# A change to a kernel

A Trainium2 kernel in raw Bass. Each change is traced through the code before it is run; then its result is given, and at the end why.

## The inputs

From the reference program:

~~~python
D_MODEL = 1024
BATCH = 1
SEQ = 1024
DEPTH = 2
DEC_BATCH = 8
DEC_SEQ = 1
PAST_LEN = 4096
PAGE_SIZE = 128
HEAD_DIM = 64
ROT_DIM = HEAD_DIM // 4
ROPE_THETA = 500000.0
DILATED_GROUPS = ((128, 1), (512, 4), (2048, 16))
N_GROUPS_A = len(DILATED_GROUPS)
N_HEADS_A = D_MODEL // HEAD_DIM
N_HEADS_B = D_MODEL // HEAD_DIM
N_KV_HEADS_B = 2
GQA_B = N_HEADS_B // N_KV_HEADS_B
WINDOW_B = 128
BLOCK_B = 128
D_FF = 2816
CONV_W = 3
N_MIXERS = 2
N_LAYERS_A = (DEPTH + 1) // 2
N_LAYERS_B = DEPTH // 2
ALPHA = (2.0 * DEPTH) ** 0.25
BETA = (8.0 * DEPTH) ** -0.25
LN_EPS = 1e-5
NEG_INF = -1e30
SCALE = 1.0 / math.sqrt(HEAD_DIM)
kernel_name = "hybrid_dilated_swa_sink_convffn_step"
~~~

The reference program's inputs, by name, type and shape:

~~~text
x_prompt: float32 [1, 1024, 1024]
x_sample: float32 [8, 1, 1024]
cache_a1: float32 [1, 8, 2, 128, 16, 64]
cache_a2: float32 [1, 8, 2, 512, 16, 64]
cache_a3: float32 [1, 8, 2, 2048, 16, 64]
cache_b: float32 [1, 8, 2, 128, 2, 64]
state_ffn: float32 [2, 8, 2, 2816]
w_qkv_a: float32 [1, 1024, 9216]
w_o_a: float32 [1, 1024, 1024]
w_qkv_b: float32 [1, 1024, 1280]
b_qkv_b: float32 [1, 1280]
sinks_b: float32 [1, 16]
w_o_b: float32 [1, 1024, 1024]
b_o_b: float32 [1, 1024]
w_up: float32 [2, 1024, 5632]
conv_w: float32 [2, 3, 2816]
conv_b: float32 [2, 2816]
w_down: float32 [2, 2816, 1024]
ln_g: float32 [2, 2, 1024]
ln_b: float32 [2, 2, 1024]
~~~

## The kernel

This version passes the check below. Parts that the changes do not touch are left out, as marked.

~~~python
import math
from contextlib import ExitStack
import numpy as np
import concourse.bass as bass
from concourse import mybir
F32 = mybir.dt.float32
F32R = mybir.dt.float32r
ALU = mybir.AluOpType
ACT = mybir.ActivationFunctionType
AX_X = mybir.AxisListType.X
P = 128
D = 1024
SEQ = 1024
NS = 8
T = SEQ + NS
# ... lines 16 to 26 left out
DFF = 2816
ALPHA = (2.0 * 2) ** 0.25
LN_EPS = 1e-5
SCALE = 1.0 / math.sqrt(HD)
BIG = 1e30
KT = D // P
PAIRS = NH // 2
QT = SEQ // P
FT = DFF // P
CHUNKS = ((0, 352), (352, 352), (704, T - 704))
NCH = len(CHUNKS)
CW = 352
KEYS = 128
def f32(ap):
    return ap.bitcast(F32)
# ... lines 42 to 63 left out
    pe.matmul(out, w_hi, x_hi, start=first, stop=False)
    pe.matmul(out, w_hi, x_lo, start=False, stop=False)
    return pe.matmul(out, w_lo, x_hi, start=False, stop=last)
# ... lines 67 to 107 left out
def mixer_a(nc, x_hi, x_lo, raw_ring, rows, dram, s_roll, s_stored):
    ctx = ExitStack()
    sems = []
    with ctx:
# ... lines 112 to 115 left out
        def sem(name):
            return semaphore(nc, "a_" + name, sems)
# ... lines 118 to 378 left out
        def _(act):
# ... lines 380 to 398 left out
            def exponentials(u):
                i, s = divmod(u, SUPER)
                q, g = pair_group(i)
                for j in range(2):
                    w0 = first_key(u, j)
                    for h in range(2):
                        c = g * 16 + h * 8 + 2 * s + j
                        need(act, s_masked, 4 * u + 2 * j + h + 1)
                        act.activation(sp[:, u % 2, j, h, w0:], sp[:, u % 2, j, h, w0:], ACT.Exp,
                                       bias=st[:, q % 2, c:c + 1], scale=-1.0,
# ... lines 409 to 438 left out
            def evacuate(i1, c):
# ... lines 440 to 448 left out
                bank = gb[(9 * i1 + c) % 2]
# ... lines 450 to 459 left out
            def body(u, i, s):
# ... lines 461 to 485 left out
                if u == NU - 3:
                    for half in range(2):
                        act.wait_ge(s_dmin, half + 1)
                        act.activation(probs[:, half, :], probs[:, half, :], ACT.Exp, scale=-1.0,
                                       bias=nmx[:, half:half + 1], accum_out=den[:, half:half + 1]).then_inc(s_dexp, 1)
# ... lines 491 to 558 left out
        def _(dve):
# ... lines 560 to 588 left out
            def factors(q):
# ... lines 590 to 604 left out
                dve.tensor_tensor(f_lo[:, :, :], fw[:, :, :], f32(f_hi[:, :, :]), ALU.subtract).then_inc(s_f, 1)
            def replicate_stats(w):
# ... lines 607 to 616 left out
                dve.tensor_tensor(copies2[w], cols[:, 32:48].unsqueeze(2).broadcast_to((P, 16, 16)),
                                  only2.unsqueeze(1).broadcast_to((P, 16, 16)), ALU.mult).then_inc(s_rep, 1)
            def merge_tile(q, j):
# ... lines 620 to 624 left out
                dve.tensor_tensor(fbm[:, :, :], x_bank[:, 0:NG * P].rearrange("p (g t) -> p g t", g=NG),
                                  o[:, p % 2, :, j * P:(j + 1) * P], ALU.mult).then_inc(s_fbm, 1)
                need(dve, s_fbm, k + 1)
                dve.tensor_reduce(o[:, p % 2, 0, j * P:(j + 1) * P], fbm[:, :, :].rearrange("p g t -> p t g"),
                                  op=ALU.add, axis=AX_X).then_inc(s_fbr, 1)
            def mask_scores(u):
# ... lines 631 to 633 left out
                for j in range(2):
                    w0 = first_key(u, j)
                    for h in range(2):
# ... lines 637 to 639 left out
                        dve.tensor_tensor_reduce(out=sp[:, u % 2, j, h, w0:],
                                                 in0=s_bank[h][:, 2 * P * j + w0:2 * P * (j + 1)], in1=mk,
                                                 scale=1.0, scalar=3.0e38, op0=ALU.add, op1=ALU.min,
                                                 accum_out=st[:, q % 2, c:c + 1]).then_inc(s_masked, 1)
            def turn(i1, r):
# ... lines 645 to 650 left out
                dve.tensor_tensor(rot[:, 0:width], rot[:, 0:width], sin[:, off:off + width], ALU.mult).then_inc(s_t1, 1)
# ... lines 652 to 687 left out
            def add_keys(i):
# ... lines 689 to 695 left out
                else:
                    dve.tensor_tensor(cols, cols, key_cols, ALU.add).then_inc(s_kadd, 1)
# ... lines 698 to 705 left out
            def normalise(half):
# ... lines 707 to 709 left out
                dve.tensor_scalar(probs[:, half, :], probs[:, half, :], den[:, col], None, ALU.mult).then_inc(s_dnorm, 1)
# ... lines 711 to 752 left out
            dve.tensor_tensor(ot, pv_bank[:, 0:PAIRS * NS].rearrange("p (m s) -> p m s", m=PAIRS), ot2,
                              ALU.add).then_inc(s_dot, 1)
        @block.tensor
        def _(pe):
# ... lines 757 to 924 left out
            def spread_own():
                pe.wait_ge(s_dn, 1)
                pe.wait_ge(s_pt, 2 * NU)
                for half in range(2):
                    for g in range(NG):
                        dst = pt_bank[1][:, g * PAIRS * NS:(g + 1) * PAIRS * NS].rearrange("p (m s) -> p m s", s=NS)
                        last = pe.matmul(dst[:, :, 4 * half:4 * half + 4], sel_h, dn[:, half, g], start=True, stop=True)
                last.then_inc(s_dfin, 1)
            def gather_heads(half, part):
                pe.wait_ge(s_dom, half + 1)
                dst = pv_bank[:, 0:PAIRS * NS].rearrange("p (m s) -> p m s", s=NS)
# ... lines 936 to 957 left out
FFN_BLOCKS = UP_BLOCKS + KT * len(DOWN_PIECES)
N_BLOCKS = NCH * (KT + FFN_BLOCKS)
N_STAGES = 2 * NCH
# ... lines 961 to 964 left out
ROWS_AT = NCH * KT + UP_BLOCKS + 4
def trunk_slots(layer):
    slots = [("o", c, m, 0) for c in range(NCH) for m in range(KT)]
    for c in range(NCH):
        slots += [(kind, c, m, j) for m in range(FT) for j, kind in enumerate("gu")]
        slots += [("d", c, m, j) for m in range(KT) for j in range(len(DOWN_PIECES))]
    if layer == 0:
        slots += [("p", 0, i, 0) for i in range(len(AHEAD))]
    return slots
def stage_of(kind, c):
    return c if kind == "o" else NCH + c
def stage_end(stage):
    return KT * (stage + 1) if stage < NCH else NCH * KT + FFN_BLOCKS * (stage - NCH + 1)
NORM = [("mean", 0, 0), ("center", 0, 0), ("square", 0, 0)]
NORM += [x for k in (1, 2, 3) for x in (("center", k, k), ("square", k, k), ("add", k, k + 1))]
NORM += [("fold", 0, 5), ("var", 0, 6), ("dev", 0, 6), ("inverse", 0, 6)]
NORM += [x for k in range(4) for x in (("scale", k, 7 + k), ("high", k, 7 + k), ("affine", k, 8 + k), ("low", k, 9 + k))]
# ... lines 982 to 987 stand in the diff
        return end + 2 + (10 if stage == 2 else 0)
    if stage == 0:
        return end + 2 + at + (1 if what == "var" else 0)
    if what == "affine":
        at += 0.5
    return (26, 66)[stage - 1] + int(2 * at) if stage < NCH else end + 2 + int(2 * at)
def norm_steps(b):
    for stage in range(N_STAGES - 1):
        for what, k, at in NORM:
            if norm_block(stage, what, at) == b:
                yield stage, what, k
def mixer_b_constants(rows):
    views, at = {}, 0
    for name, size in (("cos", T), ("sin", T), ("mask", 2 * P), ("ident", P), ("nsink", NH), ("bias", 2 + PAIRS)):
# ... lines 1002 to 1004 left out
def trunk(nc, x_hi, x_lo, banks, ring, rows, o_first, s_stored, dram, layer):
    ctx = ExitStack()
    sems = []
    final = layer == 1
# ... lines 1009 to 1013 left out
    with ctx:
        def sb(name, shape, dt=F32):
            return ctx.enter_context(nc.sbuf_tensor(f"t{layer}_" + name, shape, dt))
        def sem(name):
            return semaphore(nc, f"t{layer}_" + name, sems)
        g_bank, u_bank, z_bank, mean_bank, var_bank = banks[0:2], banks[2:4], banks[4:6], banks[6], banks[7]
# ... lines 1020 to 1025 left out
        rstd, mean_w = rows[:, a:a + CW], rows[:, a + CW:a + CW + P]
        sq2 = sb("sq2", [P, 2, CW])
        sq = sb("sq", [P, 2, CW])
        sums = sb("sums", [P, CW])
        sums2 = sb("sums2", [P, 2, CW])
        gbuf = sb("gbuf", [P, 2, CW + 2])
        acc = sb("acc", [P, 3, CW])
        hist = sb("hist", [P, FT, 2])
        gtail = sb("gtail", [P, FT, 2 + NS])
        state = sb("state", [P, FT, 2, NS])
        taps = sb("taps", [P, FT, 4])
        ln = sb("ln", [P, 2, 2, KT])
        bias = sb("bias", [P, KT])
        eps = sb("eps", [P, 1])
        s_const, s_bias, s_ohi, s_olo, s_set, s_next = (sem(x) for x in ("const", "bias", "ohi", "olo", "set", "next"))
        o_in = [sem(f"o_in{i}") for i in range(4)]
        w_in = [sem(f"w_in{i}") for i in range(RING)]
        s_whi, s_blk = sem("whi"), sem("blk")
        s_wlo = [sem("wlo_pool"), sem("wlo_dve")]
        s_first = sem("wlo_first")
        s_ze, s_zx, s_z, s_add, s_rows = (sem(x) for x in ("ze", "zx", "z", "add", "rows"))
        s_gev, s_hist, s_save, s_cv, s_conv, s_silu, s_mul, s_hhi, s_hlo = (
# ... lines 1048 to 1053 stand in the diff
            return parts[0][:, m, 0:n] if m < KT else parts[1][:, m - KT, 0:n]
        def prepared(parity):
            return len(range(parity, max(ready, 1), 2))
        def lowered(b):
            return b // 2 + 1 - prepared(b % 2)
        def arrived(b):
            return b // RING + 1 - (1 if b % RING < loaded else 0)
        def z_index(kind, c, m):
            return KT * stage_of(kind, c) + m
        def out_bank(kind, c, m):
            return banks[z_index(kind, c, m) % 6] if kind == "o" else z_bank[m % 2]
        def before_in_bank(kind, c, m):
            return z_index(kind, c, m) - (6 if kind == "o" else 2)
        def block_of(kind, c, m, j):
            if kind == "o":
                return KT * c + m
            base = NCH * KT + FFN_BLOCKS * c
# ... lines 1071 to 1092 left out
        def squared(stage, k, n):
            buf = (acc, sq2)[k - 2] if stage == N_STAGES - 1 and k > 1 else sq
            return buf[:, 0:2, 0:n]
        def two(ap, k, n):
            return ap[:, 2 * k:2 * k + 2, 0:n]
# ... lines 1098 to 1100 left out
        def _(sp):
# ... lines 1102 to 1126 left out
            if biased:
                sp.dma_start(bias[:, :], dram["bias_o"]).then_inc(s_bias, 16)
            for b in range(1, n_blocks):
# ... lines 1130 to 1132 left out
                if b == 3:
                    for dst, name in ((state[:, :, :, :], "state"), (taps[:, :, :], "taps"), (ln[:, :, :, :], "ln")):
                        sp.dma_start(dst, dram[name][layer]).then_inc(s_const, 16)
# ... lines 1136 to 1138 left out
                if stored(stage_of("d", c - 1)) and kind == "g" and m == 14:
# ... lines 1140 to 1142 left out
                    sp.dma_start(dram["yT"].rearrange("(m p) t -> p m t", p=P)[:, :, off:off + n],
                                 z[(NCH + store_y) % 2][:, :, 0:n]).then_inc(s_out, 16)
            if not final:
                views = mixer_b_constants(rows)
                sp.wait_ge(s_blk, N_BLOCKS)
# ... lines 1148 to 1152 left out
            if final:
                off, n = CHUNKS[NCH - 1]
                for k in range(KT // 2):
                    need(sp, s_y, KT * (N_STAGES - 1) + k + 1)
                    need(sp, s_yodd, k + 1)
                    sp.dma_start(two(dram["yT"].rearrange("(m p) t -> p m t", p=P)[:, :, off:off + n], k, n),
                                 two(z[(N_STAGES - 1) % 2], k, n)).then_inc(s_out, 16)
# ... lines 1160 to 1163 left out
        def _(act):
            def split(b):
# ... lines 1166 to 1168 left out
                act.copy(w_hi[:, b % RING, cols], raw[:, b % RING, cols]).then_inc(s_whi, 1)
            def split_o(c, q):
                src, hi, _ = o_part(c, q)
                need(act, o_in[q], 16 * c)
                act.copy(hi, src).then_inc(s_ohi, 1)
            def add_bias(b, c, m):
                n = CHUNKS[c][1]
                need(act, s_blk, b)
                act.activation(out_bank("o", c, m)[:, 0:n], out_bank("o", c, m)[:, 0:n], ACT.Identity,
                               bias=bias[:, m:m + 1]).then_inc(s_ze, 1)
# ... lines 1179 to 1182 left out
            def high_h(c, m):
                n = CHUNKS[c][1]
                act.wait_ge(s_mul, unit(c, m) + 1)
                act.copy(hidden(h_hi, m, n), acc[:, unit(c, m) % 3, 0:n]).then_inc(s_hhi, 1)
            def gate_rows(b, c, m):
                n = CHUNKS[c][1]
                act.wait_ge(s_blk, b)
                need(act, s_conv, unit(c, m) - 1)
                need(act, s_save, unit(c, m) - 1)
                act.copy(gbuf[:, m % 2, 2:2 + n], g_bank[m % 2][:, 0:n]).then_inc(s_gev, 1)
            def squares(stage, k):
                n, zz = CHUNKS[stage % NCH][1], z[stage % 2]
                act.wait_ge(s_zc, 4 * stage + k + 1)
                if k == 0:
                    need(act, s_red, 4 * stage)
                    need(act, s_var, stage)
                    act.activation(sums2[:, :, 0:n], two(zz, k, n), ACT.Square).then_inc(s_sq, 1)
                else:
# ... lines 1201 to 1207 stand in the diff
                need(act, s_norm, 4 * stage)
                act.activation(rstd[:, 0:n], var_bank[:, 0:n], ACT.Sqrt, bias=eps[:, 0:1]).then_inc(s_sd, 1)
            def high_x(stage, k):
                (off, n), part = CHUNKS[stage % NCH], stage // NCH
                act.wait_ge(s_norm, 4 * stage + k + 1)
                for m in (2 * k, 2 * k + 1):
                    if stored(stage) and stage == N_STAGES - 1 and m % 2:
                        continue
                    if stored(stage):
                        act.activation(z[stage % 2][:, m, 0:n], z[stage % 2][:, m, 0:n], ACT.Identity,
                                       scale=ln[:, part, 0, m:m + 1], bias=ln[:, part, 1, m:m + 1]).then_inc(s_y, 1)
                    else:
                        act.activation(x_hi[:, m, off:off + n], z[stage % 2][:, m, 0:n], ACT.Identity,
                                       scale=ln[:, part, 0, m:m + 1], bias=ln[:, part, 1, m:m + 1]).then_inc(s_xhi, 1)
            def norm(stage, what, k):
                if what == "square":
                    squares(stage, k)
                if what == "dev":
                    deviation(stage)
                if what == "high":
                    high_x(stage, k)
# ... lines 1229 to 1235 left out
            for b in range(n_blocks):
# ... lines 1237 to 1241 left out
                if kind == "o" and m == 6 and c + 1 < NCH:
                    for q in range(4):
                        split_o(c + 1, q)
                if kind == "g" and m > 1:
                    high_h(c, m - 2)
                if kind == "u":
                    gate_rows(b, c, m)
                    if m > 0:
                        silu(c, m - 1)
                if kind == "d" and m == 0 and j == 0:
                    silu(c, FT - 1)
                    high_h(c, FT - 2)
                if kind == "d" and m == 0 and j == 1:
                    high_h(c, FT - 1)
                if b == 8:
# ... lines 1257 to 1263 stand in the diff
            pool.memset(hist[:, :, :], 0.0).then_inc(s_set, 1)
            pool.memset(mean_w, 1.0 / D).then_inc(s_set, 1)
            pool.memset(eps[:, :], LN_EPS).then_inc(s_set, 1)
            def split(b):
                cols = slice(0, pieces(b) * P)
                pool.wait_ge(s_whi, b + 1 - ready)
                pool.tensor_tensor(w_lo[:, b % RING, cols], raw[:, b % RING, cols],
                                   f32(w_hi[:, b % RING, cols]), ALU.subtract).then_inc(s_wlo[0], 1)
            def add_z(kind, c, m):
                if m == 0:
                    return
                stage = stage_of(kind, c)
                zi, n, zp = z_index(kind, c, m), CHUNKS[c][1], stage % 2
                pool.wait_ge(s_z, zi + 1)
                if m == 1:
                    need(pool, s_mean, stage)
                else:
                    pool.wait_ge(s_add, 7 * stage + m - 1)
                first = z[zp][:, 0, 0:n] if m == 1 else sums[:, 0:n]
                pool.tensor_tensor(sums[:, 0:n], first, z[zp][:, m, 0:n], ALU.add).then_inc(s_add, 1)
            def low_h(c, m):
                n = CHUNKS[c][1]
                pool.wait_ge(s_hhi, unit(c, m) + 1)
                pool.tensor_tensor(hidden(h_lo, m, n), acc[:, unit(c, m) % 3, 0:n], f32(hidden(h_hi, m, n)),
                                   ALU.subtract).then_inc(s_hlo, 1)
            def norm(stage, what, k):
                n, zp, part = CHUNKS[stage % NCH][1], stage % 2, stage // NCH
                if what == "affine" and stored(stage) and stage == N_STAGES - 1:
                    m = 2 * k + 1
                    pool.wait_ge(s_norm, 4 * stage + k + 1)
                    pool.tensor_scalar(z[zp][:, m, 0:n], z[zp][:, m, 0:n], ln[:, part, 0, m:m + 1],
                                       ln[:, part, 1, m:m + 1], ALU.mult, ALU.add).then_inc(s_yodd, 1)
                if what == "affine" and not stored(stage):
                    for m in (2 * k, 2 * k + 1):
                        pool.wait_ge(s_xhi, KT * stage + m + 1)
                        pool.tensor_scalar(z[zp][:, m, 0:n], z[zp][:, m, 0:n], ln[:, part, 0, m:m + 1],
                                           ln[:, part, 1, m:m + 1], ALU.mult, ALU.add).then_inc(s_y, 1)
            for b in range(n_blocks):
# ... lines 1302 to 1312 left out
                if kind == "g":
                    if c == 0 and m == 0:
                        pool.wait_ge(s_set, 1)
                    if c > 0:
                        pool.wait_ge(s_save, unit(c - 1, m) + 1)
                    need(pool, s_conv, unit(c, m) - 1)
                    pool.tensor_copy(gbuf[:, m % 2, 0:2], hist[:, m, :]).then_inc(s_hist, 1)
                if kind == "u":
                    n = CHUNKS[c][1]
                    pool.wait_ge(s_gev, unit(c, m) + 1)
                    pool.wait_ge(s_hist, unit(c, m) + 1)
                    if c < NCH - 1:
                        pool.tensor_copy(hist[:, m, :], gbuf[:, m % 2, n:n + 2]).then_inc(s_save, 1)
                    else:
                        pool.tensor_copy(gtail[:, m, :], gbuf[:, m % 2, n - NS:n + 2]).then_inc(s_save, 1)
                if kind == "d" and m == 0 and j == 1:
                    low_h(c, FT - 1)
                if b == 8:
                    pool.wait_ge(s_const, 48)
# ... lines 1332 to 1339 stand in the diff
            def split(b):
                cols = slice(0, pieces(b) * P)
                dve.wait_ge(s_whi, b + 1 - ready)
                dve.tensor_tensor(w_lo[:, b % RING, cols], raw[:, b % RING, cols],
                                  f32(w_hi[:, b % RING, cols]), ALU.subtract).then_inc(s_wlo[1] if b % 2 else s_first, 1)
            def split_o(c, q):
                src, hi, lo = o_part(c, q)
                dve.wait_ge(s_ohi, 4 * (c - staged) + q + 1)
                dve.tensor_tensor(lo, src, f32(hi), ALU.subtract).then_inc(s_olo, 1)
            def residual(kind, c, m):
                zi, (off, n) = z_index(kind, c, m), CHUNKS[c]
                stage = stage_of(kind, c)
                dst = z[stage % 2][:, m, 0:n]
                if m % 2 == 0 and stage >= 2:
                    if stored(stage - 2):
                        dve.wait_ge(s_out, 16 * (stage - 2 - NCH + 1))
                    else:
                        dve.wait_ge(s_ln, 4 * (stage - 2) + m // 2 + 1)
                bank = out_bank(kind, c, m)[:, 0:n]
                if biased and kind == "o":
                    dve.wait_ge(s_ze, zi + 1)
                else:
                    dve.wait_ge(s_blk, block_of(kind, c, m, 2) + 1)
                dve.scalar_tensor_tensor(out=bank, in0=f32(x_hi[:, m, off:off + n]), scalar=ALPHA,
                                         in1=bank, op0=ALU.mult, op1=ALU.add).then_inc(s_zx, 1)
                dve.wait_ge(s_zx, zi + 1)
                dve.scalar_tensor_tensor(out=dst, in0=f32(x_lo[:, m, off:off + n]), scalar=ALPHA,
                                         in1=bank, op0=ALU.mult, op1=ALU.add).then_inc(s_z, 1)
# ... lines 1368 to 1372 left out
            def convolve(c, m):
# ... lines 1374 to 1380 left out
                if c == NCH - 1:
                    ins = dve.scalar_tensor_tensor(out=acc[:, unit(c, m) % 3, k:n], in0=gbuf[:, mp, 2 + k:2 + n], scalar=tap(m, 2),
                                                   in1=state[:, m, 0, :], op0=ALU.mult, op1=ALU.add)
                chain(c, m, 0, ins)
                ins = dve.scalar_tensor_tensor(out=a, in0=gbuf[:, mp, 1:1 + k], scalar=tap(m, 1), in1=a,
                                               op0=ALU.mult, op1=ALU.add)
                chain(c, m, 1, ins)
                dve.scalar_tensor_tensor(out=a, in0=gbuf[:, mp, 2:2 + k], scalar=tap(m, 2), in1=a,
                                         op0=ALU.mult, op1=ALU.add).then_inc(s_conv, 1)
            def gate(b, c, m):
                n, a = CHUNKS[c][1], acc[:, unit(c, m) % 3, :]
                dve.wait_ge(s_blk, b)
                dve.wait_ge(s_silu, unit(c, m) + 1)
                dve.tensor_tensor(a[:, 0:n], a[:, 0:n], u_bank[m % 2][:, 0:n], ALU.mult).then_inc(s_mul, 1)
            def center(stage, k):
                n = CHUNKS[stage % NCH][1]
                zz = two(z[stage % 2], k, n)
                dve.wait_ge(s_mean, stage + 1)
                dve.tensor_tensor(zz, zz, mean_bank[:, 0:n].unsqueeze(1).broadcast_to((P, 2, n)),
                                  ALU.subtract).then_inc(s_zc, 1)
            def add_squares(stage, k):
# ... lines 1402 to 1408 stand in the diff
                dve.tensor_tensor(sums2[:, 0, 0:n], sums2[:, 0, 0:n], sums2[:, 1, 0:n], ALU.add).then_inc(s_red, 1)
            def inverse(stage):
                n = CHUNKS[stage % NCH][1]
                dve.wait_ge(s_sd, stage + 1)
                dve.reciprocal(rstd[:, 0:n], rstd[:, 0:n]).then_inc(s_rstd, 1)
            def scale(stage, k):
# ... lines 1415 to 1420 stand in the diff
                off, n = CHUNKS[stage % NCH]
                dve.wait_ge(s_y, KT * stage + 2 * k + 2)
                dve.tensor_tensor(two(x_lo[:, :, off:off + n], k, n), two(z[stage % 2], k, n),
                                  f32(two(x_hi[:, :, off:off + n], k, n)), ALU.subtract).then_inc(s_ln, 1)
            def norm(stage, what, k):
                if what == "center":
                    center(stage, k)
                if what == "add":
                    add_squares(stage, k)
                if what == "fold":
                    fold_squares(stage)
                if what == "inverse":
                    inverse(stage)
                if what == "scale":
                    scale(stage, k)
                if what == "low" and not stored(stage):
                    low_x(stage, k)
            def sample_rows():
                taps_of = lambda i: taps[:, :, i].unsqueeze(2).broadcast_to((P, FT, NS))
                old, new = state[:, :, 0, :], state[:, :, 1, :]
                dve.tensor_tensor(old, old, taps_of(0), ALU.mult).then_inc(s_rows, 1)
                dve.wait_ge(s_rows, 1)
                dve.tensor_tensor(old, old, taps_of(3), ALU.add)
                dve.tensor_tensor(new, new, taps_of(1), ALU.mult).then_inc(s_rows, 1)
                dve.wait_ge(s_rows, 2)
                dve.tensor_tensor(old, old, new, ALU.add).then_inc(s_rows, 1)
# ... lines 1447 to 1452 left out
            for b in range(n_blocks):
# ... lines 1454 to 1456 left out
                if kind == "o" and m == 6 and c + 1 < NCH:
                    for q in range(4):
                        split_o(c + 1, q)
                if kind == "u":
                    convolve(c, m)
                    if m > 0:
                        gate(b - 1, c, m - 1)
                if kind == "d" and m == 0 and j == 0:
                    gate(b, c, FT - 1)
                if b == 8:
                    dve.wait_ge(s_const, 48)
                if b == ROWS_AT:
                    sample_rows()
                for stage, what, k in norm_steps(b):
# ... lines 1471 to 1479 stand in the diff
            def keep_busy(n):
                for _ in range(n):
                    pe.matmul(var_bank[:, 0:CW], x_hi[:, 0, 0:P], x_hi[:, 1, 0:CW], start=True, stop=True)
            if not staged:
                keep_busy(12)
            def operands(b):
                kind, c, m, j = slots[b]
                off, n = CHUNKS[c]
                if kind == "o":
                    if m == 0 and c > 0:
                        pe.wait_ge(s_olo, 4 * (c - staged) + 4)
                    need(pe, s_z, before_in_bank(kind, c, m) + 1)
                    return out_bank(kind, c, m), h_hi[c % 2][:, 0:KT, 0:n], h_lo[c % 2][:, 0:KT, 0:n]
                if kind == "g":
# ... lines 1494 to 1496 left out
                    if c == 0 and m < 2:
                        pe.wait_ge(s_z, NCH * KT - 6 + m + 1)
                    return g_bank[m % 2], x_hi[:, :, off:off + n], x_lo[:, :, off:off + n]
                if kind == "u":
                    need(pe, s_mul, unit(c, m) - 1)
                    if c == 0 and m < 2:
                        pe.wait_ge(s_z, NCH * KT - 4 + m + 1)
                    return u_bank[m % 2], x_hi[:, :, off:off + n], x_lo[:, :, off:off + n]
                k0, nk = KT * j, DOWN_PIECES[j]
                if m == 0:
                    pe.wait_ge(s_hlo, FT * c + k0 + nk)
# ... lines 1508 to 1511 left out
            def multiply(b):
                kind, c, m, j = slots[b]
                n, nk, wp = CHUNKS[c][1], pieces(b), b % RING
                first, last_block = kind != "d" or j == 0, kind != "d" or j == 2
# ... lines 1516 to 1525 left out
                last.then_inc(s_blk, 1)
            def project_ahead(b):
                i, wp = slots[b][2], b % RING
                pe.wait_ge(s_wlo[b % 2], lowered(b))
                for c in range(2):
                    off, n = CHUNKS[c]
                    if i == 2:
                        pe.wait_ge(s_z, N_STAGES * KT - 1 + c)
                    for kt in range(KT):
                        cols = slice(kt * P, (kt + 1) * P)
                        last = product(pe, banks[2 * i + c][:, 0:n], w_hi[:, wp, cols], w_lo[:, wp, cols],
                                       x_hi[:, kt, off:off + n], x_lo[:, kt, off:off + n], kt == 0, kt == KT - 1)
                        if (i, c, kt) == MEAN_AT:
                            norm(N_STAGES - 1, "mean")
                        if (i, c, kt) == VAR_AT:
                            norm(N_STAGES - 1, "var")
                last.then_inc(s_blk, 1)
            def norm(stage, what):
                n = CHUNKS[stage % NCH][1]
                if what == "mean":
                    if stage == 0:
                        pe.wait_ge(s_set, 3)
                    pe.wait_ge(s_add, 7 * (stage + 1))
                    need(pe, s_zc, 4 * stage)
                    pe.matmul(mean_bank[:, 0:n], mean_w, sums[:, 0:n], start=True, stop=True).then_inc(s_mean, 1)
                if what == "var":
# ... lines 1552 to 1566 stand in the diff
    with ctx:
        def sb(name, shape, dt=F32):
            return ctx.enter_context(nc.sbuf_tensor("b_" + name, shape, dt))
        def sem(name):
            return semaphore(nc, "b_" + name, sems)
        raw, w_hi, w_lo = ring
        views = mixer_b_constants(rows)
        cos, sin, mask, ident, nsink, bias = (views[name] for name in ("cos", "sin", "mask", "ident", "nsink", "bias"))
        o = sb("o", [P, 2, SEQ - CW])
        ot = sb("d_ot", [P, PAIRS, NS])
        o_hi, o_lo = o_first
        k_hi = sb("k_hi", [P, SEQ], F32R)
# ... lines 1579 to 1623 left out
        (s_scores, s_masked, s_min, s_shift, s_probs, s_es, s_den, s_rden, s_normed, s_ptr, s_pt, s_pv,
         s_oev) = (sem(x) for x in ("scores", "masked", "min", "shift", "probs", "es", "den", "rden",
# ... lines 1626 to 1628 left out
        (s_dcon, s_dk, s_dvs, s_dz, s_dkey, s_dmin, s_dexp, s_des, s_dstep, s_dnorm, s_dtr, s_dpts, s_dn, s_dval, s_dom,
         s_dfin, s_dot) = (sem("d_" + x) for x in ("con", "k", "vs", "z", "key", "min", "exp", "es", "step", "norm", "tr", "pts",
# ... lines 1631 to 1682 left out
        def _(sp_e):
# ... lines 1684 to 1702 left out
            for dst, src in ((vb, dram["cache_b"][:, 1].rearrange("b k f -> k b f")), (diag, dram["diag1"]),
                             (sel_h, dram["sel_h"]), (own[:, :, :], dram["own"]), (own_x[:, :, :, :], dram["own_x"]),
                             (sink[:, :], dram["sink_rows"])):
                sp_e.dma_start(dst, src).then_inc(s_dcon, 16)
# ... lines 1707 to 1731 left out
        def _(act):
            def split(b):
                act.wait_ge(w_in[slot(b)], 16 * ((b - 3) // 2 + 1))
                act.wait_ge(s_gemm, b - 1 if b < 5 else 3 * (b - 3))
                act.copy(w_hi[:, slot(b)], raw[:, slot(b)]).then_inc(s_whi, 1)
            def prepare(b):
                act.wait_ge(w_in[1], 16 * (3 + RING - b))
                act.wait_ge(s_gemm, (LEAD + 3 * (PAIRS - 2), LEAD + 3 * (PAIRS - 3), 1)[b])
                act.copy(w_hi[:, b], raw[:, 1]).then_inc(s_whi, 1)
            def evacuate_v(ch):
# ... lines 1742 to 1745 left out
                act.activation(vt[:, off:off + width], src[:, 0:width], ACT.Identity, bias=bias[:, AHEAD[V]:AHEAD[V] + 1]).then_inc(s_vt, 1)
            def evacuate(r):
# ... lines 1748 to 1753 left out
                act.activation(ev[:, r % 2, 0:width], src[:, 0:width], ACT.Identity, bias=bias[:, b:b + 1],
                               scale=1.0 if is_key(r) else -SCALE).then_inc(s_evac, 1)
            def high(r):
# ... lines 1757 to 1766 left out
                act.copy(place(r, k_hi, q_hi), qp[:, r % 2, 0:n]).then_inc(s_rhi, 1)
            def turned_probs(s):
                for i in range(2):
# ... lines 1770 to 1772 left out
                    act.copy(pt[s % 2][:, i, c0:], pt_bank[i][:, c0:]).then_inc(s_pt, 1)
# ... lines 1774 to 1785 left out
            def exponentials(s):
                need(act, s_min, s + 1)
                for i in range(2):
                    w0 = first_key(s, i)
                    for h in range(2):
                        act.activation(sp[:, s % 3, i, h, w0:], sp[:, s % 3, i, h, w0:], ACT.Exp,
                                       bias=nm[:, s % 3, i, h:h + 1], scale=-1.0,
# ... lines 1793 to 1810 left out
            act.copy(v[:, 0:4].rearrange("p a b c -> p (a b c)"), v_bank[0][:, :]).then_inc(s_vev, 1)
            for r in (7, 8):
                high(r)
            def body(s):
# ... lines 1815 to 1823 left out
                if s < NSTEP:
                    exponentials(s)
                    if s == 0:
                        act.wait_ge(s_vtr, 2)
                        act.copy(v[:, 4:8].rearrange("p a b c -> p (a b c)"), v_bank[1][:, :]).then_inc(s_vev, 1)
# ... lines 1829 to 1832 left out
                if s == NSTEP - 2:
                    act.wait_ge(s_dmin, 1)
                    for half in range(2):
                        act.activation(probs[:, half, 1:], gemm_bank[:, half * kc + 1:(half + 1) * kc], ACT.Exp, scale=-1.0,
                                       bias=nmx[:, half:half + 1], accum_out=dden[:, half:half + 1]).then_inc(s_dexp, 1)
                    act.activation(des, dts, ACT.Exp).then_inc(s_des, 1)
                if s == NSTEP:
                    act.wait_ge(s_dtr, 1)
                    act.copy(pts, gemm_bank[:, 0:2 * P].rearrange("p (h c) -> p h c", h=2)).then_inc(s_dpts, 1)
            steps(body)
        @block.gpsimd
        def _(pool):
            def split(b):
                need(pool, s_whi, b - 2)
                need(pool, s_wlo, b - 3)
                pool.tensor_tensor(w_lo[:, slot(b)], raw[:, slot(b)], f32(w_hi[:, slot(b)]), ALU.subtract).then_inc(s_wlo, 1)
            def prepare(b):
                pool.wait_ge(s_whi, NBLK - 3 + RING - b)
                pool.tensor_tensor(w_lo[:, b], raw[:, 1], f32(w_hi[:, b]), ALU.subtract).then_inc(s_wlo, 1)
            def rotate(r):
                off, width, n = tokens(r)
                need(pool, s_evac, r + 1)
                pool.tensor_tensor(t2[:, 0:width], ev[:, r % 2, 0:width], cos[:, off:off + width],
                                   ALU.mult).then_inc(s_t2, 1)
# ... lines 1857 to 1860 left out
                pool.tensor_tensor(qp[:, r % 2, 0:width], rot[:, 0:width], t2[:, 0:width], ALU.add).then_inc(s_qp, 1)
            def cosine(r):
# ... lines 1863 to 1867 left out
                pool.tensor_tensor(qp[:, r % 2, 0:width], ev[:, r % 2, 0:width], cos[:, off:off + width],
                                   ALU.mult).then_inc(s_t2, 1)
            def low(r):
# ... lines 1871 to 1873 left out
                pool.tensor_tensor(place(r, k_lo, q_lo), qp[:, r % 2, 0:n], f32(place(r, k_hi, q_hi)),
                                   ALU.subtract).then_inc(s_rlo, 1)
# ... lines 1876 to 1894 left out
        def _(dve):
            swap = [i ^ (ROT // 2) if i < ROT else i for i in range(32)]
            def split(b):
                need(dve, s_whi, b - 2)
                dve.tensor_tensor(w_lo[:, slot(b)], raw[:, slot(b)], f32(w_hi[:, slot(b)]), ALU.subtract).then_inc(s_wlo, 1)
            def rotate(r):
# ... lines 1901 to 1905 left out
                dve.tensor_tensor(rot[:, 0:width], rot[:, 0:width], sin[:, off:off + width], ALU.mult).then_inc(s_t1, 1)
            def rotate_early(r):
# ... lines 1908 to 1911 left out
                dve.tensor_tensor(qp[:, r % 2, 0:width], rot[:, 0:width], qp[:, r % 2, 0:width], ALU.add).then_inc(s_qp, 1)
            def low_o(s):
# ... lines 1914 to 1918 left out
                dve.tensor_tensor(o_lo[:, n, a:b], weighed(s)[:, 0:b - a], f32(o_hi[:, n, a:b]), ALU.subtract).then_inc(s_low, 1)
            def mask_scores(s):
# ... lines 1921 to 1936 left out
                dve.tensor_tensor(ts[:, s % 3], nm[:, s % 3], sink, ALU.subtract).then_inc(s_shift, 1)
            def invert(s):
                need(dve, s_probs, 4 * s + 4)
                need(dve, s_es, s + 1)
                dve.tensor_tensor(den[:, s % 3], den[:, s % 3], es[:, s % 3], ALU.add).then_inc(s_den, 1)
# ... lines 1942 to 1944 left out
                for i in range(2):
                    w0 = first_key(s, i)
                    for h in range(2):
                        dve.tensor_scalar(sp[:, s % 3, i, h, w0:], sp[:, s % 3, i, h, w0:],
                                          rden[:, s % 3, i, h:h + 1], None, ALU.mult).then_inc(s_normed, 1)
            dve.tensor_scalar(nsink[:, :], nsink[:, :], -1.0, None, ALU.mult)
            dve.tensor_scalar(bias[:, 2:], bias[:, 2:], -SCALE, None, ALU.mult).then_inc(s_prep, 1)
# ... lines 1952 to 1962 left out
            def smallest():
# ... lines 1964 to 1969 left out
                dve.tensor_tensor(dts, nmx, sink[:, 0:1].broadcast_to((P, 2)), ALU.add).then_inc(s_dmin, 1)
# ... lines 1971 to 2023 left out
        def _(pe):
# ... lines 2025 to 2110 left out
            def value_products():
# ... lines 2112 to 2118 left out
                dst = gemm_bank[:, 0:PAIRS * NS].rearrange("p (m s) -> p m s", s=NS)
# ... lines 2120 to 2122 left out
            def gather_heads():
                pe.wait_ge(s_dom, 1)
                dst = gemm_bank[:, PAIRS * NS:2 * PAIRS * NS].rearrange("p (m s) -> p m s", s=NS)
# ... lines 2126 to 2156 left out
def roll_pieces(dram, it):
    pieces = []
    for g, rows in ((2, 8), (1, 1), (0, 1), (3, 1)):
        src, dst = (dram["cache_b"], dram["roll_b"]) if g == 3 else (dram[f"cache{g}"], dram[f"roll{g}"])
# ... lines 2161 to 2174 left out
def build(nc, dram):
    x_hi = nc.alloc_sbuf_tensor("x_hi", [P, KT, T], F32R)
    x_lo = nc.alloc_sbuf_tensor("x_lo", [P, KT, T], F32R)
    raw = nc.alloc_sbuf_tensor("raw", [P, RING, KT * P], F32)
    rows = nc.alloc_sbuf_tensor("rows", [P, 2 * NG * T], F32)
# ... lines 2180 to 2182 left out
    banks = [nc.alloc_psum_tensor(f"bank{i}", [P, 512], F32) for i in range(8)]
# ... lines 2184 to 2276 left out
def kernel(**inputs):
# ... lines 2278 to 2281 left out
    dram = {k: nc.dram_tensor(k, v.shape, F32, kind="ExternalInput").ap() for k, v in ins.items()}
    dram.update({k: nc.dram_tensor(k, s, F32, kind="ExternalOutput").ap() for k, s in OUTPUTS.items()})
    dram.update({k: nc.dram_tensor(k, s, F32, kind="Internal").ap() for k, s in SCRATCH.items()})
# ... lines 2285 to 2302 left out
~~~

## The check

Each version is built for the chip and then run in the instruction-level simulator with its race detector on. The run must end, and the outputs must be finite and agree with the reference within bounds. A version can fail by a data race, a semaphore race, a deadlock, NaN or inf, wrong values, a read of memory that it has not written, or a refusal by the build. The simulator fills memory that was never written with NaN and refuses most reads of bytes that still belong to an earlier tile.

## Change 1, to the kernel above

~~~diff
--- before.py
+++ after.py
@@ -982,6 +982,7 @@
 NORM.sort(key=lambda x: x[2])
 LAST = [("mean", 0)] + [(x, k) for x in ("center", "square") for k in range(4)] + [("add", k) for k in (1, 2, 3)]
 LAST += [("fold", 0), ("var", 0), ("dev", 0), ("inverse", 0)] + [(x, k) for x in ("scale", "high", "affine", "low") for k in range(4)]
+ENDED = [(x, k) for x in ("scale", "high", "affine") for k in range(4)]
 def norm_block(stage, what, at):
     end = stage_end(stage)
     if what == "mean":
@@ -1048,6 +1049,10 @@
             sem(x) for x in ("gev", "hist", "save", "cv", "conv", "silu", "mul", "hhi", "hlo"))
         s_mean, s_zc, s_sq, s_red, s_var, s_sd, s_rstd, s_norm, s_xhi, s_y, s_yodd, s_ln, s_out = (
             sem(x) for x in ("mean", "zc", "sq", "red", "var", "sd", "rstd", "norm", "xhi", "y", "yodd", "lnd", "out"))
+        end = N_STAGES - 1
+        s_tail, s_delta, s_dsq, s_dcopy, s_less, s_var_in = (
+            sem(x) for x in ("tail", "delta", "delta_sq", "delta_copy", "less", "var_in"))
+        last_block = N_BLOCKS - 1
         def unit(c, m):
             return FT * c + m
         def hidden(parts, m, n):
@@ -1201,7 +1206,23 @@
                     if stage == N_STAGES - 1 and k == 2:
                         act.wait_ge(s_hlo, NCH * FT)
                     need(act, s_red, 4 * stage + (0 if stage == N_STAGES - 1 else k - 1))
-                    act.activation(squared(stage, k, n), two(zz, k, n), ACT.Square).then_inc(s_sq, 1)
+                    if final and stage == end and k == 3:
+                        act.activation(squared(stage, k, n)[:, 0], zz[:, KT - 2, 0:n], ACT.Square).then_inc(s_sq, 1)
+                    else:
+                        act.activation(squared(stage, k, n), two(zz, k, n), ACT.Square).then_inc(s_sq, 1)
+            def load_root():
+                act.wait_ge(s_save, NCH * FT)
+                act.activation(gbuf[:, 0, 0:1], eps[:, 0:1], ACT.Sqrt)
+            def end_of_norm():
+                n = CHUNKS[NCH - 1][1]
+                act.wait_ge(s_z, KT * N_STAGES)
+                act.wait_ge(s_red, 4 * N_STAGES)
+                act.activation(sq[:, 0, 0:n], z[end % 2][:, KT - 1, 0:n], ACT.Square).then_inc(s_sq, 1)
+                act.wait_ge(s_delta, 1)
+                act.activation(sq[:, 1, 0:n], banks[0][:, 0:n], ACT.Square).then_inc(s_dsq, 1)
+                act.copy(sq2[:, 0, 0:n], banks[0][:, 0:n]).then_inc(s_dcopy, 1)
+                act.wait_ge(s_var_in, 1)
+                act.activation(rstd[:, 0:n], sums[:, 0:n], ACT.Sqrt, bias=eps[:, 0:1]).then_inc(s_sd, 1)
             def deviation(stage):
                 n = CHUNKS[stage % NCH][1]
                 act.wait_ge(s_var, stage + 1)
@@ -1257,7 +1278,14 @@
                     act.wait_ge(s_const, 48)
                 for stage, what, k in norm_steps(b):
                     norm(stage, what, k)
-            for what, k in LAST:
+                if final and b == last_block - 2:
+                    load_root()
+                if final and b == last_block - 1:
+                    for k in range(4):
+                        squares(end, k)
+            if final:
+                end_of_norm()
+            for what, k in ENDED if final else LAST:
                 norm(N_STAGES - 1, what, k)
         @block.gpsimd
         def _(pool):
@@ -1332,8 +1360,13 @@
                 for stage, what, k in norm_steps(b):
                     norm(stage, what, k)
             if final:
-                add_z("d", NCH - 1, KT - 1)
-            for what, k in LAST:
+                n = CHUNKS[NCH - 1][1]
+                pool.wait_ge(s_dcopy, 1)
+                for k in (2, 3):
+                    zz = two(z[end % 2], k, n)
+                    pool.tensor_tensor(zz, zz, sq2[:, 0, 0:n].unsqueeze(1).broadcast_to((P, 2, n)),
+                                       ALU.subtract).then_inc(s_less, 1)
+            for what, k in ENDED if final else LAST:
                 norm(N_STAGES - 1, what, k)
         @block.vector
         def _(dve):
@@ -1402,7 +1435,47 @@
                 n = CHUNKS[stage % NCH][1]
                 dve.wait_ge(s_sq, 4 * stage + k + 1)
                 need(dve, s_red, 4 * stage + k - 1)
+                if final and stage == end and k == 3:
+                    dve.tensor_tensor(sums2[:, 0, 0:n], sums2[:, 0, 0:n], squared(stage, k, n)[:, 0], ALU.add).then_inc(s_red, 1)
+                    return
                 dve.tensor_tensor(sums2[:, :, 0:n], sums2[:, :, 0:n], squared(stage, k, n), ALU.add).then_inc(s_red, 1)
+            def center_seven():
+                off, n = CHUNKS[NCH - 1]
+                zz, shift = z[end % 2], -KT / (KT - 1)
+                dst = zz[:, KT - 1, 0:n]
+                dve.tensor_scalar(dst, f32(x_hi[:, KT - 1, off:off + n]), ALPHA, None, ALU.mult).then_inc(s_tail, 1)
+                dve.wait_ge(s_tail, 1)
+                dve.scalar_tensor_tensor(out=dst, in0=f32(x_lo[:, KT - 1, off:off + n]), scalar=ALPHA, in1=dst,
+                                         op0=ALU.mult, op1=ALU.add).then_inc(s_tail, 1)
+                dve.wait_ge(s_mean, N_STAGES)
+                for k in range(3):
+                    dve.scalar_tensor_tensor(out=two(zz, k, n), in0=mean_bank[:, 0:n].unsqueeze(1).broadcast_to((P, 2, n)),
+                                             scalar=shift, in1=two(zz, k, n), op0=ALU.mult, op1=ALU.add).then_inc(s_zc, 1)
+                dve.scalar_tensor_tensor(out=zz[:, KT - 2, 0:n], in0=mean_bank[:, 0:n], scalar=shift, in1=zz[:, KT - 2, 0:n],
+                                         op0=ALU.mult, op1=ALU.add).then_inc(s_zc, 1)
+                dve.wait_ge(s_tail, 2)
+                dve.scalar_tensor_tensor(out=dst, in0=mean_bank[:, 0:n], scalar=shift, in1=dst,
+                                         op0=ALU.mult, op1=ALU.add).then_inc(s_tail, 1)
+                for k in (1, 2, 3):
+                    add_squares(end, k)
+                fold_squares(end)
+            def less_delta(k):
+                n = CHUNKS[NCH - 1][1]
+                zz = two(z[end % 2], k, n)
+                dve.tensor_tensor(zz, zz, banks[1][:, 0:n].unsqueeze(1).broadcast_to((P, 2, n)), ALU.subtract)
+            def end_of_norm():
+                n = CHUNKS[NCH - 1][1]
+                dst = z[end % 2][:, KT - 1, 0:n]
+                dve.wait_ge(s_blk, N_BLOCKS)
+                dve.wait_ge(s_tail, 3)
+                dve.tensor_tensor(dst, dst, out_bank("d", NCH - 1, KT - 1)[:, 0:n], ALU.add).then_inc(s_z, 1)
+                dve.wait_ge(s_delta, 2)
+                less_delta(0)
+                dve.wait_ge(s_var, N_STAGES)
+                dve.wait_ge(s_dsq, 1)
+                dve.tensor_tensor(sums[:, 0:n], var_bank[:, 0:n], sq[:, 1, 0:n], ALU.subtract).then_inc(s_var_in, 1)
+                less_delta(1)
+                inverse(end)
             def fold_squares(stage):
                 n = CHUNKS[stage % NCH][1]
                 dve.wait_ge(s_red, 4 * stage + 3)
@@ -1415,6 +1488,8 @@
                 n = CHUNKS[stage % NCH][1]
                 zz = two(z[stage % 2], k, n)
                 dve.wait_ge(s_rstd, stage + 1)
+                if final and stage == end and k > 1:
+                    dve.wait_ge(s_less, k - 1)
                 dve.tensor_tensor(zz, zz, rstd[:, 0:n].unsqueeze(1).broadcast_to((P, 2, n)),
                                   ALU.mult).then_inc(s_norm, 1)
             def low_x(stage, k):
@@ -1471,9 +1546,11 @@
                     norm(stage, what, k)
                 for tile in tile_due(b):
                     residual(*tile)
+                if final and b == last_block - 1:
+                    center_seven()
             if final:
-                residual("d", NCH - 1, KT - 1)
-            for what, k in LAST:
+                end_of_norm()
+            for what, k in ENDED if final else LAST:
                 norm(N_STAGES - 1, what, k)
         @block.tensor
         def _(pe):
@@ -1552,15 +1629,31 @@
                     pe.wait_ge(s_red, 4 * (stage + 1))
                     need(pe, s_sd, stage)
                     pe.matmul(var_bank[:, 0:n], mean_w, sums2[:, 0, 0:n], start=True, stop=True).then_inc(s_var, 1)
+            def mean_of_seven():
+                n = CHUNKS[NCH - 1][1]
+                pe.wait_ge(s_add, 7 * end + KT - 2)
+                pe.wait_ge(s_zc, 4 * end)
+                pe.matmul(mean_bank[:, 0:n], mean_w, sums[:, 0:n], start=True, stop=True).then_inc(s_mean, 1)
+            def end_of_norm():
+                n = CHUNKS[NCH - 1][1]
+                pe.wait_ge(s_red, 4 * N_STAGES)
+                pe.wait_ge(s_sd, end)
+                pe.matmul(var_bank[:, 0:n], mean_w, sums2[:, 0, 0:n], start=True, stop=False)
+                pe.wait_ge(s_z, KT * N_STAGES)
+                for bank in banks[0:2]:
+                    pe.matmul(bank[:, 0:n], mean_w, z[end % 2][:, KT - 1, 0:n], start=True, stop=True).then_inc(s_delta, 1)
+                pe.wait_ge(s_sq, 4 * N_STAGES + 1)
+                pe.matmul(var_bank[:, 0:n], mean_w, sq[:, 0, 0:n], start=False, stop=True).then_inc(s_var, 1)
             for b in range(N_BLOCKS):
                 for stage, what, k in norm_steps(b):
                     norm(stage, what)
+                if final and b == last_block - 1:
+                    mean_of_seven()
                 multiply(b)
             for b in range(N_BLOCKS, n_blocks):
                 project_ahead(b)
             if final:
-                for what, k in LAST:
-                    norm(N_STAGES - 1, what)
+                end_of_norm()
 def mixer_b(nc, x_hi, x_lo, banks, ring, rows, o_first, s_stored, dram):
     ctx = ExitStack()
     sems = []
~~~

### Trace

1. Hunks in order.
   - Module: new list `ENDED` (scale, high, affine).
   - trunk: `end = 5`, six new semaphores, `last_block = N_BLOCKS - 1`.
   - ACT: `squares` k == 3 covers only tile 6. `load_root` writes `gbuf[:, 0, 0:1]`. `end_of_norm` writes `sq`, `sq2`, `rstd`. Squares run in the loop at `last_block - 1`.
   - Pool: the last `add_z` goes. Two subtractions on `z` pairs 2 and 3 arrive.
   - DVE: `center_seven`, `less_delta`, `end_of_norm`, and a wait in `scale`.
   - PE: `mean_of_seven` into bank 6. `end_of_norm` writes banks 7, 0 and 1.

2. Arithmetic. KT = 8, N_STAGES = 6, and the last chunk has n = 1032 - 704 = 328. `sums` holds tiles 0..6 and `mean_w` is 1/1024, so `mean_bank` is 7/8 of the mean of seven tiles. `shift = -KT / (KT - 1)` makes that a full subtraction. The seven tiles then sum to zero, and the remaining mean is delta = sum(z7)/1024. The variance is the mean of squares minus delta squared, which is `var_bank - sq[:, 1]`. Subtracting delta from all eight tiles completes the centring. The values are right.

3. Does `mean_of_seven` ask for a reachable count? `pe.wait_ge(s_add, 7 * end + KT - 2)` is 41. Five stages give 35 and m = 1..6 give 6 more. `s_zc` at 20 frees bank 6 from stage 4's readers. The left-out lines decide in which block `residual` m = 6 and `add_z` m = 6 are issued, so a stall there can be neither shown nor excluded.

4. `center_seven` on DVE. `dst` is `z[1][:, 7]`. Its old contents went out by DMA, and DVE already waited `s_out` at 16 in the even-m residuals of stage 5. The chain on `dst` waits `s_tail` 1, then 2, and ends at 3. Tiles 0..6 are altered after `s_mean` 6. That implies `s_add` 41, hence every Pool read and, through `s_z` 47, every residual write. Each operation has at most one PSUM input, `mean_bank`, which is legal for VectorE.

5. Squares. For k = 0, `s_red` 20 and `s_var` 5 free `sums2`. For k = 1, 2, 3 the targets are `sq`, `acc` and `sq2`; `acc` is guarded by `s_hlo` 66. The fourth `s_zc` increment (24) is tile 6's, matching the narrowed k = 3. `add_squares` for k = 1, 2, 3 wait `s_sq` 22, 23, 24 and raise `s_red` to 23, and `fold_squares` takes it to 24. ACT's squares wait for none of these later increments, so ACT and DVE do not form a cycle.

6. `load_root` overwrites one column of `gbuf`. `s_save` 66 covers Pool's reads. DVE's last convolution precedes its last gate on the same FIFO queue, and ACT waited for that gate's `s_mul` in `high_h(c, FT - 1)`. Nothing printed reads the column afterwards.

7. PE `end_of_norm`. `s_sd` 5 shows ACT is done with stage 4's variance. Bank 7 takes `start=True, stop=False`, and later `start=False` at the same columns. The intervening matmuls target banks 0 and 1, so their `first_mm` does not clear bank 7's bits; the Trainium skill's PSUM page confines that clearing to the output's own bank. The old gate rows of banks 0 and 1 were read long before, behind the `s_hlo` wait of the down blocks. `s_sq` 25 is ACT's square of tile 7. `s_var` becomes 6.

8. ACT `end_of_norm`. Writes to `sq[:, 0]`, `sq[:, 1]` and `sq2[:, 0]` follow `s_red` 24, so DVE's reads are finished. Bank 0 is read after `s_delta` 1 while PE may already write bank 1. Those are separate banks, so there is no collision.

9. Which PE reads precede Pool's in-place write? PE runs:
   `for bank in banks[0:2]:` and `pe.matmul(bank[:, 0:n], mean_w, z[end % 2][:, KT - 1, 0:n], ...).then_inc(s_delta, 1)`.
   Both matmuls stream `z[1][:, 7]`. The first raises `s_delta` to 1, the second to 2. ACT waits only `act.wait_ge(s_delta, 1)`, then squares and copies bank 0 and raises `s_dcopy`. Pool waits only `pool.wait_ge(s_dcopy, 1)`. For k = 3, `two(z, 3, n)` is tiles 6 and 7, so it writes `z[1][:, 7]`.

10. Could another line order the second matmul before that write? `dve.wait_ge(s_delta, 2)` stands on DVE, and Pool takes nothing from DVE between `s_dcopy` and its subtractions. `s_var` 6 comes from PE afterwards, but Pool does not wait for it. ACT's other waits before the copy are `s_z` 48 and `s_red` 24, both earlier than the second matmul. Pool's k = 2 subtraction only delays the k = 3 one; it is no wait on PE. The Trainium skill's overview says the engines run in parallel and synchronise only through semaphores. The read of tile 7 for bank 1 and Pool's write of tile 7 are therefore unordered. Elapsed time probably keeps the values right, but no semaphore edge connects the two accesses.

11. Remaining DVE end. `s_blk` N_BLOCKS precedes the read of bank 5, and `s_tail` 3 precedes the add, which makes `s_z` 48. `less_delta(0)` and `less_delta(1)` read bank 1 after `s_delta` 2. They carry no increment, but `scale` waits `s_rstd` 6 from the later reciprocal on DVE's FIFO queue. `sums` is overwritten after PE's read, as `s_mean` 6 shows. `rstd` is overwritten by ACT after `s_var_in`, behind stage 4's scales. `scale` for k = 2 and 3 waits `s_less` 1 and 2, matching Pool's two increments.

12. Tail. Pool's affine on odd tiles waits `s_norm`, ACT's `high_x` does the same for even tiles, and the printed store waits keep their counts. Layer 0 keeps `LAST` and is untouched.

13. Weighing. Arithmetic, counts and operand rules hold in the printed lines. One pair lacks an order on every schedule: PE's second delta matmul reading `z[1][:, 7]` and Pool's k = 3 subtraction writing it. The race detector is the likely first complaint. A detector that judged only by actual overlap in time might let it through, and a stall from the unseen issue blocks is a lesser possibility. The forecast is a data race.

Verdict before the run: it fails with a data race (chance of passing: 30 in 100).

### Result

The version failed with a data race.

~~~text
RaceCondition: Single-core race (core 0)
WRITE(rows) without proper synchronization with prior op READ(rows) which is PE instruction #19575, but this WRITE is only synchronized with PE instructions through #19574.
Prior Instruction I-40382 :  PE Matmult out=[dt.float32@bank1_set:[[512, 128], [1, 328]]] in=[dt.float32@rows_set+5280:[[6192, 128], [1, 328]], dt.float32@rows_set+6048:[[6192, 128], [1, 128]]] start_tensor_calc=True stop_tensor_calc=True tile_size=(128, 128) tile_position=(0, 0)  update:S[t1_delta]++1
Current Instruction I-33182 :  PL TensorTensor out=[dt.float32@rows_set+4928:[[6192, 128], [352, 2], [1, 328]]] in=[dt.float32@rows_set+4928:[[6192, 128], [352, 2], [1, 328]], dt.float32@t1_sq2_set:[[704, 128], [0, 2], [1, 328]]] op=AluOpType.subtract  update:S[t1_less]++1
~~~

## Trying a fix

Steps 9 and 10 found it. PE #19575 is the bank1 matmul; its `rows_set+5280` is 352 past Pool's 4928, hence tile 7. Synchronization through #19574 is `s_delta` 1. Pool must itself wait for `s_delta` 2, leaving ACT's early bank 0 work alone.

~~~diff
--- before.py
+++ after.py
@@ -1363,4 +1363,5 @@
                 n = CHUNKS[NCH - 1][1]
                 pool.wait_ge(s_dcopy, 1)
+                pool.wait_ge(s_delta, 2)
                 for k in (2, 3):
                     zz = two(z[end % 2], k, n)
~~~

Both delta matmuls must now finish before Pool alters tile 7. Neither waits on Pool's subtractions, so the wait closes no cycle, and the count of 2 is exactly what PE raises. The k = 2 subtraction is held too, harmlessly. The remaining risk is a second race that this one hid, perhaps around the end stores or left-out lines. The printed chains for `sq`, `sums` and `rstd` look ordered, so a pass is likely. Chance of passing: 88 in 100.

The patched version passed the check.

The pass confirms that `s_delta` 2 closes the pair, that no other race was hidden behind it, and that the added wait closes no cycle; the patched version was not run on a chip. The patch cures the fault. It gives up one overlap: the k = 2 subtraction, on tiles 4 and 5, is held as well, though the second matmul does not read them. A wait only before k = 3 would keep it.

## Why change 1 failed

Every earlier read of the bytes by another engine needs a chain of waits before the overwrite; the code and the message decide this, and the Trainium skill's overview page likewise says that engines synchronise only through semaphores. Before the change no printed PE line streamed `z`: the mean matmul read `sums`, so in the printed lines an in-place write of `z` had no PE reader to wait for.

On a chip the hazard is equally unordered. ACT's two passes over bank 0 come before Pool's write and probably outlast the second matmul, so whether values would be harmed is unclear (not run).

The trace in hindsight. Steps 9 and 10 decided it, and the message names exactly their pair.

Recounted: `s_add` 7 × 5 + 6 = 41, `s_zc` 20 then 24, `s_red` 23 then 24, `s_sq` 25, `s_hlo` 66 and `s_z` 48 all agree with the code.

Step 3 left a possible stall in unprinted issue blocks open; the patched version, with the same blocks, passed, so it does not occur. Step 13's doubt about a detector that judges by overlap in time is settled by the report. Step 4's `s_out` wait rests on `stored`, which is left out. Step 10's "Elapsed time probably keeps the values right" is a guess, not run.

To carry over. When an in-place overwrite is released through a chain that starts at a counted semaphore, check that every earlier reader of those bytes on another engine is covered by that count or ordered by another wait: here two matmuls read one tile, the chain began after the first, and no other wait covered the second.
